# A change to a kernel

A Trainium2 kernel in raw Bass. Each change is traced through the code before it is run; then its result is given, and at the end why.

## The inputs

From the reference program:

~~~python
D_MODEL = 1024
BATCH = 1
SEQ = 128
DEPTH = 2
DEC_BATCH = 1
DEC_SEQ = 512
PAST_LEN = 128
GRID_W = 64
N_MIXERS = 2
N_ATTN_LAYERS = (DEPTH + N_MIXERS - 1) // N_MIXERS
N_POOL_LAYERS = DEPTH // N_MIXERS
N_HEADS = 8
N_KV_HEADS = 2
HEAD_DIM = 128
GROUP = N_HEADS // N_KV_HEADS
QKV_DIM = (N_HEADS + 2 * N_KV_HEADS) * HEAD_DIM
ROPE_AXIS_DIM = HEAD_DIM // 2
ROPE_THETA = 10000.0
Q_BLOCK = 128
POOL_WINDOWS = (2, 4, 8, 16)
N_POOL_GROUPS = 4
POOL_GROUP_DIM = D_MODEL // N_POOL_GROUPS
PEER_HEADS = 8
PEER_N_KEYS = 128
PEER_N_EXPERTS = PEER_N_KEYS * PEER_N_KEYS
PEER_TOPK = 16
PEER_QUERY_DIM = 256
PEER_HALF = PEER_QUERY_DIM // 2
PEER_BLOCK = 128
EPS = 1e-6
kernel_name = "hybrid_dit_gqa_pool_peer_step"
_drawn_inputs = setup_inputs
def setup_inputs(seed: int = 0) -> dict:
    key = jax.random.key(seed)
    ks = jax.random.split(key, 24)
    f32 = jnp.float32
    nrm = lambda k, shp: jax.random.normal(k, shp, f32)
    return {
        "x_prompt": nrm(ks[0], (BATCH, SEQ, D_MODEL)),
        "x_sample": nrm(ks[1], (DEC_BATCH, DEC_SEQ, D_MODEL)),
        "cache_k": nrm(ks[2], (DEC_BATCH, N_ATTN_LAYERS, PAST_LEN, N_KV_HEADS, HEAD_DIM)),
        "cache_v": nrm(ks[3], (DEC_BATCH, N_ATTN_LAYERS, PAST_LEN, N_KV_HEADS, HEAD_DIM)),
        "c": nrm(ks[4], (DEC_BATCH, D_MODEL)),
        "c_ctx": nrm(ks[5], (D_MODEL,)),
        "ada_w": nrm(ks[6], (DEPTH, D_MODEL, 6 * D_MODEL)) * (0.5 * D_MODEL ** -0.5),
        "ada_b": nrm(ks[7], (DEPTH, 6 * D_MODEL)) * 0.02,
        "norm_mix_g": 1.0 + 0.1 * nrm(ks[8], (DEPTH, D_MODEL)),
        "norm_ffn_g": 1.0 + 0.1 * nrm(ks[9], (DEPTH, D_MODEL)),
        "final_norm_g": 1.0 + 0.1 * nrm(ks[10], (D_MODEL,)),
        "attn_w_qkv": nrm(ks[11], (N_ATTN_LAYERS, D_MODEL, QKV_DIM)) * D_MODEL ** -0.5,
        "attn_q_norm_g": 1.0 + 0.1 * nrm(ks[12], (N_ATTN_LAYERS, HEAD_DIM)),
        "attn_k_norm_g": 1.0 + 0.1 * nrm(ks[13], (N_ATTN_LAYERS, HEAD_DIM)),
        "attn_w_o": nrm(ks[14], (N_ATTN_LAYERS, N_HEADS * HEAD_DIM, D_MODEL)) * (N_HEADS * HEAD_DIM) ** -0.5,
        "pool_w": nrm(ks[15], (N_POOL_LAYERS, N_POOL_GROUPS, POOL_GROUP_DIM, POOL_GROUP_DIM)) * POOL_GROUP_DIM ** -0.5,
        "pool_scale": 1.0 + 0.1 * nrm(ks[16], (N_POOL_LAYERS, D_MODEL)),
        "peer_wq": nrm(ks[17], (DEPTH, D_MODEL, PEER_HEADS * PEER_QUERY_DIM)) * D_MODEL ** -0.5,
        "peer_keys": nrm(ks[18], (DEPTH, PEER_HEADS, 2, PEER_N_KEYS, PEER_HALF)) * PEER_HALF ** -0.5,
        "peer_u": nrm(ks[19], (DEPTH, PEER_N_EXPERTS, D_MODEL)) * D_MODEL ** -0.5,
        "peer_v": nrm(ks[20], (DEPTH, PEER_N_EXPERTS, D_MODEL)),
    }
def setup_inputs(seed=0):
    import zlib
    import numpy as np
    out = dict(_drawn_inputs(seed))
    spreads = {}
    factors = {'attn_q_norm_g': 2.679}
    for name, (base, spread) in spreads.items():
        noise = np.random.default_rng([zlib.crc32(name.encode()), seed]).standard_normal(out[name].shape)
        drawn = base * np.exp(spread * noise) if base else spread * noise
        out[name] = __import__('jax').numpy.asarray(drawn.astype(out[name].dtype))
    for name, factor in factors.items():
        out[name] = (out[name] * factor).astype(out[name].dtype)
    return out
~~~

## The kernel

This version passes the check below. Parts that the changes do not touch are left out, as marked.

~~~python
from contextlib import ExitStack
import numpy as np
import concourse.bass as bass
from concourse import mybir
ALU = mybir.AluOpType
ACT = mybir.ActivationFunctionType
AX = mybir.AxisListType
F32 = mybir.dt.float32
U32 = mybir.dt.uint32
P = 128
D = 1024
K = D // P
DEPTH = 2
TS, TP = 512, 128
T = TS + TP
TILES = T // P
SEGS = ((0, TS), (TS, T))
NH, NKV, HD = 8, 2, 128
KT = (P + TS) // P
SCALE = HD ** -0.5
EPS = 1e-6
WINDOWS = (2, 4, 8, 16)
PH, NKEY, TOPK = 8, 128, 16
HP = 2 * PH
BLOCKS = ((0, 1, 16), (1, 2, 8), (3, 4, 4), (7, 9, 2))
CANDS = sum(n * w for _, n, w in BLOCKS)
NCAND = CANDS - 1
NE = NKEY * NKEY
CH = 512
NADA = 6 * D // CH
NMIX = 2 * D // CH
PAD = 8
PW = PAD + TS + 2 * PAD + TP + PAD
PSEG = ((PAD, PAD + TS), (3 * PAD + TS, 3 * PAD + T))
LOWEST = -3.0e38
GT = 2
DT = TILES - GT
TD = DT * P
NG = GT * P
RING = 8
GROUP = 8
GROUPS = NKEY // GROUP
ITERS = GROUPS // 2
ROWS = NG // ITERS
PER = ROWS // GROUP
PAIRS = NKEY // 2
XCUT = 4
XK = K // XCUT
TB = 64
HOT = 4
SLOTS = 4
HALF = PH // 2
TH = T // 2
QG = NH // 2
UNITS = 2 * TILES
CHUNKS = 4 * TILES
SCR = 3
F32R = mybir.dt.float32r
O_C = 0
O_B = O_C + 2 * K
O_G = O_B + DEPTH * 6 * K
O_H = O_G + 5 * K
O_PS = O_H + 2
N_SMALL = O_PS + K
C_ID, C_ONE, C_ROT, C_IO, C_SEL = 0, P, 2 * P, 3 * P, 4 * P
C_TH = C_SEL + 2
C_RT = C_TH + TOPK
N_RT = sum(w - 1 for w in WINDOWS)
N_CONST = C_RT + N_RT
CG = 4
CW = P // CG
ADA_FIRST = [(0, j) for j in range(NMIX)]
ADA_MID = [(0, j) for j in range(NMIX, 5 * D // CH)]
ADA_LATER = ([(0, j) for j in range(5 * D // CH, NADA)] + [(1, j) for j in range(3 * D // CH)],
             [(1, j) for j in range(5 * D // CH, NADA)])
EARLY = [("ada",) + a for a in ADA_FIRST[2:]]
ADA_POOL = [(1, j) for j in range(3 * D // CH, 5 * D // CH)]
def order_of_units():
    def norm(i):
        return [(("norm", i), "A"), (("ntok", i), "A"), (("nrow", i), "A")]
    def ada(some, i):
        return ([(("ada",) + some[i], "A")] if i < len(some) else []) + ([(("adat",) + some[i - 1], "A")] if i else [])
    first = lambda kind, j: ((kind,) + ADA_FIRST[j], "M")
    o = [first("ada", 0), first("ada", 1), first("adat", 0), (("norm", 0), "A"), first("ada", 2), (("ntok", 0), "A"),
# ... lines 85 to 118 left out
def chunk_at(t, p):
    return p if t % 2 == 0 else 3 - p
def place_of(t, j):
    return chunk_at(t, j)
def half_at(t, p):
    return p if t % 2 == 0 else 1 - p
def route_order(L):
    late = [("ada",) + a for a in ADA_LATER[L]]
    done = []
    def next_ada():
        unit = late[len(done)]
        done.append(unit)
        return [unit] + ([("adat",) + done[-2][1:]] if len(done) > 1 else [])
    def queries(t, some):
        return [("wq", L, t, chunk_at(t, p)) for p in some]
    o = queries(0, range(4)) + queries(1, range(4))
# ... lines 135 to 147 left out
def build(nc, ins, outs):
    xT_d, small_d, const_d, trig_d, ck_d, cv_d, ada_d, qkv_d, wo_d, pw_d, wq_d, keys_d, u_d, v_d, uT_d, vP_d = ins
    y_d, nk_d, nv_d = outs
    ORDER = order_of_units()
    A, Dn, Tn, Mn, Nn = {}, {}, {}, {}, {}
    BEFORE, R, R_END = {}, {}, {}
# ... lines 154 to 167 left out
    STORES, LAST_LOAD, SHARED = {}, {}, {}
# ... lines 169 to 188 left out
    CN = {c[0]: n for n, c in enumerate(chunks)}
    for unit, first_use in SHARED.items():
        CN[unit] = CN[first_use]
    with ExitStack() as ctx:
        def sb(name, shape, dt=F32, where=None):
            return (where or ctx).enter_context(nc.sbuf_tensor(name, shape, dt))
        def sem(name):
            return ctx.enter_context(nc.semaphore(name))
        bankA = [ctx.enter_context(nc.psum_tensor(f"bankA{i}", [P, 1024], F32)) for i in range(2)]
        bankD = [ctx.enter_context(nc.psum_tensor(f"bankD{i}", [P, 1024], F32)) for i in range(2)]
        gates_d = nc.dram_tensor("gates_scratch", [TD // TB, P, NKEY, TB], F32).ap()
# ... lines 200 to 218 left out
        ident = const[:, C_ID:C_ID + P]
# ... lines 220 to 224 left out
        with ExitStack() as front:
# ... lines 226 to 236 left out
                prob = sb("prob", [P, 2, KT * P], where=att)
# ... lines 238 to 249 left out
            QT, OT = qT[:, 0:NH, :], qT[:, NH:2 * NH, :]
# ... lines 251 to 253 left out
            def split_pair(flat, b):
                pair = flat[:, b * 2 * D:(b + 1) * 2 * D]
                return pair[:, 0:D], pair[:, D:2 * D]
# ... lines 257 to 334 left out
        t_free = sem("t_free")
# ... lines 336 to 352 left out
        pth_ready = sem("pth_ready")
# ... lines 354 to 414 left out
        NSPLIT = NH + NKV + 2
        QFIRST = NKV + 2
        def split_chunk(u):
            if u < QFIRST:
                return CN[("qkv", 2)]
            if u < NSPLIT:
                return CN[("qkv", (u - QFIRST) // 4)]
            return CN[("wo", (u - NSPLIT) // 4)]
        def split_source(u):
            w = wch[:, split_chunk(u) % 2, :].rearrange("p (k n) -> p k n", n=CH)
            if NKV <= u < QFIRST:
                k0 = (u - NKV) * (K // 2)
                return w[:, k0:k0 + K // 2, NKV * HD:CH]
            return w[:, :, u % 4 * P:(u % 4 + 1) * P]
        def split_parts(u):
            some = vw_split if NKV <= u < QFIRST else pw_split if u < NSPLIT else ow_split
            n = NKV * HD if NKV <= u < QFIRST else P
            return [part.rearrange("p (k n) -> p k n", n=n) for part in some[u % 2]]
        def turned_head(n):
            return bankD[0][:, n % 2 * 512:n % 2 * 512 + TS]
        def of_unit(table, n):
            h, t = divmod(n, TILES)
            i = t * QG + h % QG
            return table[:, h // QG, i:i + 1]
        def split_of(head):
            return head - NH if head >= NH else QFIRST + head
        @block.sync
        def _(sp):
            def source(name):
                if name[0] == "ada":
                    return ada_d[name[1], name[2]]
                if name[0] == "qkv":
                    return qkv_d[name[1]]
                if name[0] == "wo":
                    return wo_d[name[1]]
                if name[0] == "wq":
                    return wq_d[name[1], name[3]]
                return pw_d
            def store_gates(L, t):
                for half in range(2):
                    n = (L * DT + t) * 2 + half
                    sp.wait_ge(g_out, (n + 1) * (TB // HOT) + 2)
                    sp.dma_start(gates_d[2 * t + half], gbuf[:, half, :, :]).then_inc(stored[half], 16)
            def load_u(L, p, slot):
                sp.dma_start(uraw[:, slot, :], uT_d[L, bass.ds(p, 1)].rearrange("o p n -> (o p) n")
                             ).then_inc(uraw_ready[slot], 16)
            def load_v(L, p, slot):
                sp.dma_start(vraw[:, slot, :], vP_d[L, bass.ds(p, 1)].rearrange("o p n -> (o p) n")
                             ).then_inc(vraw_ready[slot], 16)
            def load_gates(e, slot):
                sp.dma_start(wflat[:, slot * ngp:(slot + 1) * ngp].rearrange("p (b n) -> p b n", n=4 * TB),
                             gates_d[:, :, bass.ds(e, 4), :].rearrange("b p i t -> p b (i t)")
                             ).then_inc(gp_ready[slot], 16)
            def expert_loads(L):
                def group(g, last=False):
                    for p in range(GROUP // 2):
                        q = g * GROUP + (2 * p + L * NKEY)
                        if not (last and p >= 2):
                            sp.wait_ge(ul_ready, q + (2 + 2))
                            load_u(L, g * (GROUP // 2) + (p + 2), p % 2)
                            sp.wait_ge(vl_ready, q + (2 + 2))
                            load_v(L, g * (GROUP // 2) + (p + 2), p % 2)
                        if p % 2 and not last:
                            sp.wait_ge(wm_ready, q + (2 + 4))
                            load_gates(g * GROUP + (2 * p + 6), p // 2)
# ... lines 480 to 494 left out
            for n, (name, last) in enumerate(chunks):
# ... lines 496 to 528 left out
                if n in LAST_LOAD:
                    L = LAST_LOAD[n]
# ... lines 531 to 539 left out
        def _(pool):
            pool.sem_inc(hotg_ready, 1)
            for u in range(QFIRST):
                pool.wait_ge(whi_ready, u + 1)
                hi, lo = split_parts(u)
                pool.tensor_tensor(lo, split_source(u), hi.bitcast(F32), ALU.subtract).then_inc(wlo_first, 1)
            for L in range(DEPTH):
                if L == 1:
# ... lines 548 to 573 left out
                def scale_hot(t):
                    pool.wait_ge(pickT_ready, t + 1 + L * DT)
                    with pool.Fori(0, P // HOT // SLOTS) as k:
                        for b in range(SLOTS):
                            pool.wait_ge(hot_ready, (t + L * DT) * (P // HOT) + k * SLOTS + (b + 1))
                            pool.sem_inc(pool_passed, 1)
                            t0 = k * SLOTS * HOT + b * HOT
                            pool.tensor_tensor(
                                hot[:, b, 0, :, :], hot[:, b, 0, :, :],
                                pickT[:, 2, bass.ds(t0, HOT)].unsqueeze(2).to_broadcast([P, HOT, P]),
                                ALU.mult).then_inc(hotg_ready, 1)
                def gather(table, slot, g):
                    pool.indirect_dma_start(
                        out=row_buf[slot], out_offset=None, in_=table.rearrange("l e d -> (l e) d"),
                        in_offset=bass.IndirectOffsetOnAxis(ap=idxc[:, g % 2, slot:slot + 1], axis=0),
                    ).then_inc(row_ready[slot], 16)
                def gather_ring(table, i, it, g):
                    pool.wait_ge(rows_free, it * ROWS + (g * RING + 1))
                    rows_of = bass.ds(i * ROWS + g * RING, RING) if not isinstance(i, int) else slice(
                        i * ROWS + g * RING, i * ROWS + (g + 1) * RING)
                    pool.tensor_copy(idxc[:, g % 2, :], idx[:, rows_of]).then_inc(idx_copied, 1)
                    pool.wait_ge(idx_copied, it * (ROWS // RING) + (g + 1))
                    pool.sem_inc(pool_passed, 1)
                    for j in range(RING):
                        pool.wait_ge(rows_free, it * ROWS + (g * RING + j + 1))
                        pool.sem_inc(pool_passed, 1)
                        gather(table, j, g)
# ... lines 601 to 618 left out
        def _(act):
# ... lines 620 to 623 left out
            def turn_and_score(u):
                L = u // CHUNKS
                act.wait_ge(qT_full, u + 1)
                act.copy(qTt[:, :], turned[L]).then_inc(qT_copied, 1)
                if u >= SCR:
                    act.wait_ge(sc_used, u - SCR + 1)
                act.wait_ge(sc_full, u + 1)
                act.copy(sc[:, u % SCR, :, :], scored[L].rearrange("p (c n) -> p c n", n=NKEY)).then_inc(sc_copied, 1)
            def exponent(L, t):
                act.wait_ge(gexp_in, L * TILES + t + 1)
                act.activation(gt[:, t % 2, :], gt[:, t % 2, :], ACT.Exp).then_inc(gexp_out, 1)
            def keep_gates(L, t):
                for half in range(2):
                    n0 = ((L * DT + t) * 2 + half) * (TB // HOT)
                    act.wait_ge(stored[half], 16 * (L * DT + t + 1))
                    with act.Fori(0, TB // HOT // 2) as k:
                        for b in range(2):
                            act.wait_ge(g_full, k * 2 + (n0 + b + 1 + SLOTS))
                            act.copy(gbuf[:, half, :, bass.ds(k * 2 * HOT + b * HOT, HOT)],
                                     bankD[1][:, b * 512:(b + 1) * 512].rearrange("p (t i) -> p i t", i=NKEY)
                                     ).then_inc(g_out, 1)
            def route(L):
                waiting = None
                for name in route_order(L):
                    kind = name[0]
                    if kind == "wq":
# ... lines 650 to 654 left out
                        act.wait_ge(r_full, n + 1)
                        act.copy(qtok[:, :], ring[L][n % 2]).then_inc(r_free, 1)
                        waiting = (L * TILES + name[2]) * 4 + place_of(name[2], name[3])
                        continue
                    if kind == "picks":
                        continue
                    if kind == "ada":
                        n = R[name]
                        act.wait_ge(r_full, n + 1)
                        act.copy(adar[:, name[2] % 2, :], ring[L][n % 2]).then_inc(r_free, 1)
                    elif kind == "adat":
                        n = R[name]
                        act.wait_ge(r_full, n + 1)
                        j = name[2]
                        act.copy(mod[:, name[1], j // 2, 4 * (j % 2):4 * (j % 2) + 4, :],
                                 ring[L][n % 2][:, 0:8].rearrange("p (m c) -> p m c", c=2)).then_inc(r_free, 1)
                    if waiting is not None:
# ... lines 672 to 676 left out
                    elif kind == "htok":
                        act.wait_ge(stored[1], 16 * ((L + 1) * DT + 1))
                        act.copy(hh[:, :, :], hT[:, :, 0:TD]).then_inc(split_h, 1)
                        for j in range(GT):
                            act.wait_ge(htok_full, L * GT + j + 1)
                            act.copy(htok[:, j, :], htok_bank[L][j][:, :]).then_inc(htok_ready, 1)
                exponent(L, TILES - 1)
            def experts(L):
                def split_u(q, b, c, n):
                    act.wait_ge(a_done, q + 1)
                    act.sem_inc(act_passed, 1)
                    act.wait_ge(uraw_ready[b], n * 16 + 16)
                    act.copy(uh[:, c, :], uraw[:, b, c * D:(c + 1) * D]).then_inc(uh_ready, 1)
                def group(g, last=False):
                    for c in range(GROUP):
# ... lines 692 to 700 left out
                        act.wait_ge(vraw_ready[b], n * 16 + 16)
                        act.copy(vh[:, c % 2, :], vraw[:, b, c % 2 * D:(c % 2 + 1) * D]).then_inc(vh_ready, 1)
                        act.wait_ge(wm_ready, q + 5)
                        act.copy(wh[:, c % 2, :], wt[:, c % 2, :]).then_inc(wh_ready, 1)
                        if not (last and c >= GROUP - 2):
                            split_u(q + 2, 1 - b, c % 2, n + b)
# ... lines 707 to 717 left out
                act.wait_ge(v_done, (L + 1) * NKEY + 2)
                act.copy(ytok[:, 0, :], ybank[0][:, :]).then_inc(yt_act, 1)
                act.copy(ytok[:, 2, :], ybank[2][:, :]).then_inc(yt_act, 1)
            def split_weight(u):
                n = split_chunk(u)
                act.wait_ge(chunk_ready[n % 2], 16 * (n // 2 + 1))
                act.copy(split_parts(u)[0], split_source(u)).then_inc(whi_ready, 1)
            def shift(i):
                L, half = divmod(i, 2)
                for k in range(K):
                    act.wait_ge(scaled, i * K + k + 1)
                    dst = [hhi[:, k, a:b] for a, b in SEGS] if i == 0 else [pads[:, k, q0:q1] if i == 2 else hT[:, k, a:b] for (a, b), (q0, q1) in zip(SEGS, PSEG)]
                    for c, (a, b) in enumerate(SEGS):
                        last = act.activation(dst[c], hT[:, k, a:b], ACT.Identity,
                                              bias=mod[:, L, 3 * half, k, c:c + 1])
                    last.then_inc(h_ready, 1)
                if i:
                    act.sem_inc(a_free, 1)
            act.sem_inc(gelu_ready, 2)
            act.sem_inc(g_out, 2)
            for name, cls in ORDER:
                kind = name[0]
                if kind == "experts":
                    route(name[1])
                    experts(name[1])
                if kind == "wo" and name[1] < K - 2:
                    act.wait_ge(d_full, Dn[name] + 1)
                    split_weight(NSPLIT + name[1] + 2)
                if cls == "T" and name[1] % TILES < TILES - 1:
                    h, t = divmod(name[1], TILES)
                    if t == 0 and h >= 2:
                        act.wait_ge(m_full, Mn[("pv", h - 2)] + 1)
                    act.wait_ge(t_full, Tn[name] + 1)
                    act.copy(PTh[:, h % 2, :, t * P:(t + 1) * P],
                             bankD[0][:, 0:KT * P].rearrange("p (j q) -> p j q", q=P)).then_inc(pth_ready, 1)
                if cls not in ("A", "M"):
                    continue
                n = (Mn if cls == "M" else A)[name]
                bank = bankD[1] if cls == "M" else bankA[n % 2]
                if kind == "norm":
                    i = name[1]
                    if i == 0:
                        act.wait_ge(step, 1)
                    act.activation(actg[:, 0:1], epsb[:, 0:1], ACT.Sqrt)
                    for k in range(K):
                        if i == 0:
                            act.wait_ge(x_ready[k // XK], 16)
                        if i in (1, 3):
                            act.wait_ge(d_free, Dn[("wo", k) if i == 1 else ("pool", k | 1)] + 1)
                        elif i:
                            act.wait_ge(d_free, Dn[("ob", i // 2 - 1, k)] + 1)
                        act.activation(sq[:, k, :], xT[:, k, :], ACT.Square).then_inc(sq_ready, 1)
                    act.wait_ge(a_full, n + 1)
                    act.copy(std[:, :], bank[:, 0:T]).then_inc(a_free, 1)
                    continue
                if kind == "nrow":
                    if name[1] < 4:
                        shift(name[1])
                    continue
                if kind == "score":
                    act.wait_ge(negmax_ready, name[1] + 1)
                    if name[1] >= 2:
                        act.wait_ge(t_full, Tn[("pt", name[1] - 2)] + 1)
                act.wait_ge(m_full if cls == "M" else a_full, n + 1)
                free = m_free if cls == "M" else a_free
                if kind == "ada":
                    act.copy(adar[:, name[2] % 2, :], bank[:, 0:CH]).then_inc(free, 1)
                elif kind == "adat":
                    L, j = name[1:]
                    act.copy(mod[:, L, j // 2, 4 * (j % 2):4 * (j % 2) + 4, :],
                             bank[:, 0:8].rearrange("p (m c) -> p m c", c=2)).then_inc(free, 1)
                    if name[1:] == ADA_FIRST[-1]:
# ... lines 790 to 794 left out
                elif kind == "qsum":
                    act.copy(std[:, :], bank[:, 0:T]).then_inc(m_free, 1)
                elif kind == "qtok":
                    act.activation(rq[:, name[1], :], bank[:, 0:TILES * QG], ACT.Sqrt, bias=epsb[:, 0:1],
# ... lines 799 to 815 left out
                elif kind == "proj":
                    b = name[1] % 2
                    halves = bank[:, :].rearrange("p (s n) -> p s n", n=512)[:, :, 0:TH]
                    act.activation(hsq[:, b, :].rearrange("p (s n) -> p s n", n=TH), halves, ACT.Square
                                   ).then_inc(hsq_ready, 1)
                    act.copy(qraw[:, b, :].rearrange("p (s n) -> p s n", n=TH), halves).then_inc(a_free, 1)
                    split_weight(QFIRST + name[1] - NH)
                elif kind == "hsum":
# ... lines 824 to 828 left out
                elif kind == "v":
                    dst = vA[:, 1 + name[1], :] if name[1] < TILES - 1 else vP[:, :]
                    act.copy(dst, bank[:, 0:NKV * HD]).then_inc(a_free, 1)
                elif kind == "score":
                    b = name[1] % 2
                    w = KT * P if name[1] % TILES < TILES - 1 else P
                    if name[1] == 0:
                        act.wait_ge(att_in, 48)
                        act.wait_ge(a_free, A[("v", TILES - 1)] + 1)
                        act.copy(vhi, vA[:, :, :]).then_inc(vhi_ready, 1)
                    act.activation(prob[:, b, 0:w], bank[:, 0:w], ACT.Exp, bias=smx[:, b, 1:2],
                                   scale=of_unit(rq, name[1]), accum_out=smx[:, b, 2:3]).then_inc(a_free, 1)
                elif kind == "pv":
                    act.copy(OT[:, name[1], :], bank[:, 0:T]).then_inc(m_free, 1)
                    act.wait_ge(m_free, n + 1)
                    act.copy(ohi[:, name[1], :], OT[:, name[1], :]).then_inc(ohi_ready, 1)
                    if name[1] == NH - 2:
                        act.wait_ge(rope_done, NH + NKV)
# ... lines 847 to 849 left out
        def _(v):
            steps = [0]
            def then(ins):
                steps[0] += 1
                ins.then_inc(step, 1)
                v.wait_ge(step, steps[0])
            def mark(ins):
                steps[0] += 1
                ins.then_inc(step, 1)
                return steps[0]
            def modulation(L, j0, j1, norms):
                bias = small[:, O_B + L * 6 * K:O_B + (L + 1) * 6 * K].rearrange("p (j k) -> p j k", j=6)
                last = ("adat", L, j1 * D // CH - 1)
# ... lines 863 to 878 left out
            def norm(i):
# ... lines 880 to 893 left out
                for k in range(K):
                    for c, (a, b) in enumerate(((0, T),) if i == 4 else SEGS):
                        gain = small[:, O_G + 4 * K + k:O_G + 4 * K + k + 1] if i == 4 else amod[:, L, n, k, c:c + 1]
                        last = v.scalar_tensor_tensor(out=hT[:, k, a:b], in0=xT[:, k, a:b], scalar=gain,
                                                      in1=row[:, a:b], op0=ALU.mult, op1=ALU.mult)
                    last.then_inc(y_ready if i == 4 else scaled, 1)
                if i == 0:
                    for k in range(K):
                        v.wait_ge(h_ready, k + 1)
                        for c, (a, b) in enumerate(SEGS):
                            last = v.scalar_tensor_tensor(out=hlo[:, k, a:b], in0=hT[:, k, a:b],
                                                          scalar=mod[:, 0, 0, k, c:c + 1], in1=hhi[:, k, a:b].bitcast(F32),
                                                          op0=ALU.add, op1=ALU.subtract)
                        last.then_inc(hlo_ready, 1)
            def weight_rest(u):
                v.wait_ge(whi_ready, u + 1)
                hi, lo = split_parts(u)
                v.tensor_tensor(lo, split_source(u), hi.bitcast(F32), ALU.subtract).then_inc(wlo_ready, 1)
            def head_rest(h):
                v.wait_ge(ohi_ready, h + 1)
                v.tensor_tensor(olo[:, h, :], OT[:, h, :], ohi[:, h, :].bitcast(F32), ALU.subtract).then_inc(olo_ready, 1)
            def update(name, m, gate_of, segs=SEGS, halves=False):
                n = Dn[name]
                v.wait_ge(d_full, n + 1)
                for a, b in segs:
                    c = 0 if a < TS else 1
                    o = 512 - TH if halves and a >= TH else 0
                    last = v.scalar_tensor_tensor(out=xT[:, m, a:b], in0=bankD[n % 2][:, a + o:b + o],
                                                  scalar=mod[:, gate_of[0], gate_of[1], m, c:c + 1],
                                                  in1=xT[:, m, a:b], op0=ALU.mult, op1=ALU.add)
                last.then_inc(d_free, 1)
            def attention():
                v.wait_ge(att_in, 48)
                def key_norm(j):
                    v.wait_ge(a_free, A[("hsum", NH + j)] + 1)
                    then(v.reciprocal(hstd[:, j, :], hstd[:, j, :]))
                    g = small[:, O_H + 1:O_H + 2]
                    v.scalar_tensor_tensor(out=kP[:, j, :], in0=qraw[:, j, TS:T], scalar=g, in1=hstd[:, j, TS:T],
                                           op0=ALU.mult, op1=ALU.mult)
                    v.scalar_tensor_tensor(out=qn[:, j, 0:TS], in0=qraw[:, j, 0:TS], scalar=g, in1=hstd[:, j, 0:TS],
                                           op0=ALU.mult, op1=ALU.mult).then_inc(kn_ready, 1)
                def rotary(head):
# ... lines 936 to 946 left out
                    v.wait_ge(d_free, n + 1)
                    dst = QT[:, head, 0:TS] if head < NH else kA[:, head - NH, P:KT * P]
                    v.tensor_tensor(dst, ropes[:, 0, :], ropes[:, 1, :], ALU.add).then_inc(rope_done, 1)
                def query_factors(g):
                    v.wait_ge(m_free, Mn[("qtok", g)] + 1)
                    then(v.reciprocal(rq[:, g, :], rq[:, g, :]))
                    then(v.tensor_scalar(rqn[:, g, :], rq[:, g, :], -SCALE, None, ALU.mult))
                    then(v.tensor_scalar(rq[:, g, :], rq[:, g, :], SCALE, None, ALU.mult))
                for j in range(NKV):
                    key_norm(j)
                    weight_rest(QFIRST + j)
                for j in range(NKV):
                    rotary(NH + j)
                for h in range(NH):
                    if h < NH - 2:
                        weight_rest(QFIRST + 2 + h)
                    rotary(h)
                for g in range(2):
                    query_factors(g)
                def row_max(n):
                    w = KT * P if n % TILES < TILES - 1 else P
                    u = A[("score", n)]
                    if n >= 2:
                        v.wait_ge(prob_ready, n - 1)
                    v.wait_ge(a_full, u + 1)
                    then(v.tensor_reduce(smx[:, n % 2, 0:1], bankA[u % 2][:, 0:w], AX.X, ALU.max))
                    v.tensor_scalar(smx[:, n % 2, 1:2], smx[:, n % 2, 0:1], of_unit(rqn, n), None, ALU.mult
                                    ).then_inc(negmax_ready, 1)
                def normalise(n):
                    w = KT * P if n % TILES < TILES - 1 else P
                    v.wait_ge(a_free, A[("score", n)] + 1)
                    then(v.reciprocal(smx[:, n % 2, 3:4], smx[:, n % 2, 2:3]))
                    v.tensor_scalar(prob[:, n % 2, 0:w], prob[:, n % 2, 0:w], smx[:, n % 2, 3:4], None, ALU.mult
                                    ).then_inc(prob_ready, 1)
                def keep_transposed(n):
                    h, t = divmod(n, TILES)
                    if t == 0 and h >= 2:
                        v.wait_ge(m_full, Mn[("pv", h - 2)] + 1)
                    v.wait_ge(t_full, Tn[("pt", n)] + 1)
                    if t < TILES - 1:
                        v.wait_ge(pth_ready, h * (TILES - 1) + t + 1)
                        v.tensor_tensor(PTl[:, h % 2, :, t * P:(t + 1) * P],
                                        bankD[0][:, 0:KT * P].rearrange("p (j q) -> p j q", q=P),
                                        PTh[:, h % 2, :, t * P:(t + 1) * P].bitcast(F32), ALU.subtract).then_inc(t_free, 1)
                    else:
                        v.tensor_copy(PTp[:, h % 2, :], bankD[0][:, 0:P]).then_inc(t_free, 1)
                for n in range(NH * TILES + 2):
                    if n < NH * TILES:
                        row_max(n)
                    if n == 2:
                        v.wait_ge(vhi_ready, 1)
                        v.tensor_tensor(vlo, vA[:, 0:KT - 1, :], vhi[:, 0:KT - 1, :].bitcast(F32), ALU.subtract)
                        v.tensor_tensor(vlast[:, :], vA[:, KT - 1, :], vhi[:, KT - 1, :].bitcast(F32), ALU.subtract
                                        ).then_inc(vlo_ready, 1)
                    if 1 <= n <= NH * TILES:
                        normalise(n - 1)
                    if n >= 2:
                        keep_transposed(n - 2)
                    if n % TILES == TILES - 1 and n // TILES >= 1:
                        head_rest(n // TILES - 1)
                weight_rest(NSPLIT)
                weight_rest(NSPLIT + 1)
                head_rest(NH - 1)
                modulation(0, 2, 5, (1,))
                for m in range(K):
                    update(("wo", m), m, (0, 2), ((0, TH), (TH, TS), (TS, T)), True)
                    if m < K - 2:
                        weight_rest(NSPLIT + m + 2)
            def pooling():
                v.wait_ge(pads_zeroed, 1)
                edge = C_RT
                for j, win in enumerate(WINDOWS):
                    half = win // 2
                    v.wait_ge(h_ready, 2 * K + 2 * j + 2)
                    if j:
                        v.wait_ge(pooled_ready, j)
                    centre = pads[:, 2 * j:2 * j + 2, :]
# ... lines 1024 to 1036 left out
                    edge += win - 1
                    for c, (a, b) in enumerate(SEGS):
                        q0, q1 = PSEG[c]
                        last = v.scalar_tensor_tensor(out=sq[:, 2 * j:2 * j + 2, a:b], in0=cur[:, :, q0 - half:q1 - half],
                                                      scalar=1.0 / win, in1=centre[:, :, q0:q1],
                                                      op0=ALU.mult, op1=ALU.subtract)
                    last.then_inc(pooled_ready, 1)
                    if j:
# ... lines 1045 to 1048 left out
            def routing(L):
                by_tile = lambda x: x[:, :].rearrange("p (s t) -> p t s", t=GT)
                heads = lambda x: x.rearrange("p (h k) -> p h k", k=TOPK)
                def search(t, p):
# ... lines 1053 to 1055 left out
                    found = [0] * 8
                    for some in ((0,), (1,)) if t == 0 and p == 0 else ((0, 1),):
                        sets = [(4 * j + i, j, i, i % 2, 2 * half_at(t, j) + i // 2) for j in some for i in range(4)]
                        seen, left = {}, {}
                        for n, j, i, c, h in sets:
# ... lines 1061 to 1150 left out
                def share(t):
                    g3 = heads(gt[:, t % 2, :])
                    out = g3 if t < DT else heads(by_tile(gate)[:, t - DT, :])
                    v.tensor_tensor(out, g3, gsum.unsqueeze(2).to_broadcast([P, PH, TOPK]), ALU.mult
                                    ).then_inc(routed, 1)
                def normalise(t):
                    v.wait_ge(gexp_out, L * TILES + t + 1)
                    then(v.tensor_reduce(gsum, heads(gt[:, t % 2, :]), AX.X, ALU.add))
                    then(v.reciprocal(gsum, gsum))
                    share(t)
                def row_numbers(t):
                    i1, i2 = i12[:, t % 2, 0, :], i12[:, t % 2, 1, :]
                    v.wait_ge(mask_done, L * UNITS + 2 * t + 2)
                    v.scalar_tensor_tensor(out=by_tile(idx)[:, t - DT, :], in0=i1, scalar=float(NKEY), in1=i2,
                                           op0=ALU.mult, op1=ALU.add).then_inc(idx_ready, 1)
# ... lines 1166 to 1206 left out
            def experts(L):
                def split_u(q, b, c):
                    v.wait_ge(uh_ready, q + 1)
                    v.tensor_tensor(ul[:, c, :], uraw[:, b, c * D:(c + 1) * D], uh[:, c, :].bitcast(F32), ALU.subtract
                                    ).then_inc(ul_ready, 1)
                def u_row(g, r):
                    n = (g + L * 2 * ITERS) * (ROWS // RING) + r // RING
                    v.wait_ge(row_ready[r % RING], n * 16 + 16)
                    v.tensor_tensor_reduce(out=row_buf[r % RING], in0=row_buf[r % RING], in1=htok[:, r % GT, :],
                                           scale=1.0, scalar=0.0, op0=ALU.mult, op1=ALU.add,
                                           accum_out=a8[:, r:r + 1]).then_inc(rows_free, 1)
                def v_row(g, r):
                    it = g - ITERS + (L * 2 + 1) * ITERS
                    v.wait_ge(row_ready[r % RING], (it * (ROWS // RING) + r // RING) * 16 + 16)
                    v.wait_ge(rows_free, it * ROWS + (RING + r - 1))
                    v.scalar_tensor_tensor(out=acc[:, r % GT, :], in0=row_buf[r % RING], scalar=a8[:, r:r + 1],
                                           in1=acc[:, r % GT, :], op0=ALU.mult, op1=ALU.add).then_inc(rows_free, 1)
                def group(g, row, last=False):
                    for c in range(GROUP):
# ... lines 1226 to 1232 left out
                        v.tensor_tensor(vl[:, c % 2, :], vraw[:, b, c % 2 * D:(c % 2 + 1) * D],
                                        vh[:, c % 2, :].bitcast(F32), ALU.subtract).then_inc(vl_ready, 1)
                        v.wait_ge(wh_ready, q + 1)
                        v.tensor_tensor(wl[:, c % 2, :], wt[:, c % 2, :], wh[:, c % 2, :].bitcast(F32), ALU.subtract
# ... lines 1237 to 1260 left out
                def v_group(g, last=False):
                    it = g - ITERS + (L * 2 + 1) * ITERS
                    v.wait_ge(rows_free, it * ROWS + RING)
                    i0 = (g - ITERS) * ROWS
                    v.tensor_copy(a8[:, :], actg[:, i0:i0 + ROWS] if last else actg[:, bass.ds(i0, ROWS)]
                                  ).then_inc(step, 1)
                    v.wait_ge(step, g - ITERS + (steps[0] + 1))
                    v.sem_inc(dve_passed, 1)
                    group(g, v_row, last)
# ... lines 1270 to 1304 left out
        def _(pe):
            def chunk(name, cols=CH):
                if name[1:] in ADA_POOL[:-1]:
                    i = ADA_POOL.index(name[1:])
                    pe.wait_ge(adap_ready[i], 16)
                    return adap[:, i, :].rearrange("p (k n) -> p k n", n=cols)
                if name in EARLY:
                    i = EARLY.index(name)
                    pe.wait_ge(early_ready[i], 16)
                    return early_buf[i].rearrange("p (k n) -> p k n", n=cols)
                n = CN[name]
                pe.wait_ge(chunk_ready[n % 2], 16 * (n // 2 + 1))
                return wch[:, n % 2, :].rearrange("p (k n) -> p k n", n=cols)
            def unit_at(u):
                L, t, p = u // CHUNKS, u % CHUNKS // 4, u % 4
                return ("wq", L, t, chunk_at(t, p))
            def keep_warm(n):
                for i in range(n):
                    pe.matmul(bankD[1][:, 512:1024], ident, const[:, 0:512], start=True, stop=True)
            def turn(u):
                L = u // CHUNKS
                pe.wait_ge(r_free, R[unit_at(u)] + 1)
                if u:
                    pe.wait_ge(qT_copied, u)
                for i in range(4):
                    last = pe.transpose(turned[L][:, i * P:(i + 1) * P], qtok[:, i * P:(i + 1) * P], ident)
                last.then_inc(qT_full, 1)
            def score(u):
                L = u // CHUNKS
                pe.wait_ge(keys_ready, 16 * (L + 1))
                pe.wait_ge(qT_copied, u + 1)
                if u:
                    pe.wait_ge(sc_copied, u)
                for i in range(4):
                    last = pe.matmul(scored[L][:, i * P:(i + 1) * P], qTt[:, i * P:(i + 1) * P],
                                     keys[:, 4 * unit_at(u)[3] + i, :],
                                     start=True, stop=True)
                last.then_inc(sc_full, 1)
            def gates(L, t):
                with pe.Fori(0, P // HOT // SLOTS) as k:
                    for b in range(SLOTS):
                        n = k * SLOTS + ((L * DT + t) * (P // HOT) + b)
                        pe.wait_ge(g_out, n + 1)
                        pe.wait_ge(hotg_ready, n + 2)
                        o = b % 2 * 512
                        for j in range(HOT):
                            last = pe.matmul(bankD[1][:, o + j * P:o + (j + 1) * P],
                                             hot[:, b, 1, j, :], hot[:, b, 0, j, :], start=True, stop=True)
                        last.then_inc(g_full, 1)
            def picks(L, t):
                if t == 0:
                    pe.wait_ge(d_free, Dn[("wo", K - 1) if L == 0 else ("pool", K - 1)] + 1)
                pe.wait_ge(routed, L * TILES + t + 1)
                pe.wait_ge(mask_done, L * UNITS + 2 * t + 2)
                if L * DT + t:
                    pe.wait_ge(pickT_ready, L * DT + t)
                pe.transpose(bankD[0][:, 0:P], i12[:, t % 2, 0, :], ident)
                pe.transpose(bankD[0][:, P:2 * P], i12[:, t % 2, 1, :], ident)
                pe.transpose(bankD[0][:, 2 * P:3 * P], gt[:, t % 2, :], ident).then_inc(pickT_full, 1)
            def route(L):
                waiting = None
# ... lines 1366 to 1417 left out
                def scan(q, c):
                    pe.wait_ge(gelu_ready, q + 1)
                    pe.wait_ge(ul_ready, q + 3)
                    for k in range(K):
                        hi, lo = uh[:, c, k * P:(k + 1) * P], ul[:, c, k * P:(k + 1) * P]
                        pe.matmul(abank[c], hi, hh[:, k, :], start=k == 0, stop=False)
                        pe.matmul(abank[c], hi, hl[:, k, :], start=False, stop=False)
                        last = pe.matmul(abank[c], lo, hh[:, k, :], start=False, stop=k == K - 1)
                    last.then_inc(a_done, 1)
                def spread(q, c, first, final):
                    pe.wait_ge(vl_ready, q + 3)
                    pe.wait_ge(wl_ready, q + 3)
                    for t in range(DT):
                        hi, lo = wh[:, c, t * P:(t + 1) * P], wl[:, c, t * P:(t + 1) * P]
                        for a in range(0, D, 512):
                            y = ybank[t][:, a:a + 512]
                            pe.matmul(y, hi, vh[:, c, a:a + 512], start=first, stop=False)
                            pe.matmul(y, hi, vl[:, c, a:a + 512], start=False, stop=False)
                            last = pe.matmul(y, lo, vh[:, c, a:a + 512], start=False, stop=final)
                    last.then_inc(v_done, 1)
                def group(g, first=False, last=False):
                    for c in range(GROUP):
                        q = g * GROUP + (c + L * NKEY)
                        if not (last and c == GROUP - 1):
                            scan(q + 1, (c + 1) % 2)
                        spread(q, c % 2, first and c == 0, last and c == GROUP - 1)
# ... lines 1444 to 1471 left out
            def high_part(c, bank):
                u = split_of(c)
                pe.wait_ge(whi_ready, u + 1)
                pe.wait_ge(wlo_ready, u - QFIRST + 1)
                hi, lo = split_parts(u)
                for k in range(K):
                    for w, first in ((hi, k == 0), (lo, False)):
                        for i in range(2):
                            pe.matmul(bank[:, i * 512:i * 512 + TH], w[:, k, :], hhi[:, k, i * TH:(i + 1) * TH],
                                      start=first, stop=False)
            def low_part(c, bank):
                hi = split_parts(split_of(c))[0]
                for k in range(K):
                    if c == NH:
                        pe.wait_ge(hlo_ready, k + 1)
                    for i in range(2):
                        last = pe.matmul(bank[:, i * 512:i * 512 + TH], hi[:, k, :], hlo[:, k, i * TH:(i + 1) * TH],
                                         start=False, stop=k == K - 1)
                return last
# ... lines 1491 to 1493 left out
            for name, cls in ORDER:
# ... lines 1495 to 1504 left out
                if cls == "T" and n:
                    pe.wait_ge(t_free, n)
                if cls == "M" and n:
                    pe.wait_ge(m_free, n)
# ... lines 1509 to 1540 left out
                elif kind == "nrow":
                    pe.wait_ge(rstd_ready, name[1] + 1)
                    for t in range(TILES):
                        last = pe.matmul(bank[:, t * P:(t + 1) * P], rstd[:, t:t + 1].to_broadcast([P, P]), ident,
                                         start=True, stop=True)
                elif kind == "proj":
# ... lines 1547 to 1564 left out
                elif kind == "qtok":
                    pe.wait_ge(m_free, Mn[("qsum", name[1])] + 1)
                    for t in range(TILES):
                        last = pe.matmul(bank[:, t * QG:(t + 1) * QG], std[:, t * P:(t + 1) * P], ident[:, 0:P:CW],
                                         start=True, stop=True)
                elif kind == "rot":
# ... lines 1571 to 1574 left out
                        pe.wait_ge(kn_ready, head - NH + 1)
                    last = pe.matmul(turned_head(n), rotp, qn[:, head % 2, 0:TS], start=True, stop=True)
                elif kind == "v":
                    t = name[1]
                    y = bank[:, 0:NKV * HD]
                    for k in range(K):
                        u = NKV + k // (K // 2)
                        if t == 0:
                            pe.wait_ge(whi_ready, u + 1)
                            pe.wait_ge(wlo_first, u + 1)
                        hi, lo = [part[:, k % (K // 2), :] for part in split_parts(u)]
                        tok = slice(t * P, (t + 1) * P)
                        pe.matmul(y, hhi[:, k, tok], hi, start=k == 0, stop=False)
                        pe.matmul(y, hhi[:, k, tok], lo, start=False, stop=False)
                        last = pe.matmul(y, hlo[:, k, tok], hi, start=False, stop=k == K - 1)
                elif kind == "score":
                    h, t = divmod(name[1], TILES)
                    if t == 0:
                        pe.wait_ge(rope_done, NKV + h + 1)
                    if name[1] == 0:
                        pe.wait_ge(att_in, 48)
                    kv = h // (NH // NKV)
                    q = QT[:, h, t * P:(t + 1) * P]
                    if t < TILES - 1:
                        pe.matmul(bank[:, 0:512], q, kA[:, kv, 0:512], start=True, stop=True)
                        last = pe.matmul(bank[:, 512:KT * P], q, kA[:, kv, 512:KT * P], start=True, stop=True)
                    else:
                        last = pe.matmul(bank[:, 0:P], q, kP[:, kv, :], start=True, stop=True)
                elif kind == "pt":
                    if name[1] == 0:
                        pe.wait_ge(d_free, Dn[("rot", NH - 1)] + 1)
                    pe.wait_ge(prob_ready, name[1] + 1)
                    for j in range(KT if name[1] % TILES < TILES - 1 else 1):
                        last = pe.transpose(bank[:, j * P:(j + 1) * P], prob[:, name[1] % 2, j * P:(j + 1) * P], ident)
                elif kind == "pv":
                    h = name[1]
                    kv = h // (NH // NKV)
                    pe.wait_ge(t_free, Tn[("pt", h * TILES + TILES - 1)] + 1)
                    pe.wait_ge(a_free, A[("v", TILES - 1)] + 1)
                    pe.wait_ge(vlo_ready, 1)
                    for j in range(KT):
                        cols = slice(kv * HD, (kv + 1) * HD)
                        pe.matmul(bank[:, 0:TS], vhi[:, j, cols], PTh[:, h % 2, j, :], start=j == 0, stop=False)
                        pe.matmul(bank[:, 0:TS], vhi[:, j, cols], PTl[:, h % 2, j, :], start=False, stop=False)
                        rest = vlo[:, j, cols] if j < KT - 1 else vlast[:, cols]
                        pe.matmul(bank[:, 0:TS], rest, PTh[:, h % 2, j, :], start=False, stop=j == KT - 1)
                    last = pe.matmul(bank[:, TS:T], vP[:, kv * HD:(kv + 1) * HD], PTp[:, h % 2, :], start=True, stop=True)
                elif kind == "wo":
                    m = name[1]
                    u = NSPLIT + m
                    pe.wait_ge(whi_ready, u + 1)
                    pe.wait_ge(wlo_ready, u - QFIRST + 1)
                    hi, lo = split_parts(u)
                    for h in range(NH):
                        if m == 0:
                            pe.wait_ge(ohi_ready, h + 1)
                        for w, first in ((hi, h == 0), (lo, False)):
                            for i in range(2):
                                pe.matmul(bank[:, i * 512:i * 512 + TH], w[:, h, :], ohi[:, h, i * TH:(i + 1) * TH],
                                          start=first, stop=False)
                        if m == 0:
                            pe.wait_ge(olo_ready, h + 1)
                        for i in range(2):
                            last = pe.matmul(bank[:, i * 512:i * 512 + TH], hi[:, h, :], olo[:, h, i * TH:(i + 1) * TH],
                                             start=False, stop=h == NH - 1)
                elif kind == "ob":
                    L, m = name[1:]
# ... lines 1642 to 1645 left out
                    for t in range(TILES):
                        src = ytok[:, t, m * P:(m + 1) * P] if t < DT else acc[:, t - DT, m * P:(m + 1) * P]
                        last = pe.transpose(bank[:, t * P:(t + 1) * P], src, ident)
                elif kind == "pool":
                    m = name[1]
# ... lines 1651 to 1688 left out
def kernel(x_prompt, x_sample, cache_k, cache_v, c, c_ctx, ada_w, ada_b, norm_mix_g, norm_ffn_g,
# ... lines 1690 to 1721 left out
    in_aps = [nc.dram_tensor("in_" + n, a.shape, F32, kind="ExternalInput").ap() for n, a in ins.items()]
    out_aps = [nc.dram_tensor("out_" + n, s, F32, kind="ExternalOutput").ap() for n, s in outs.items()]
# ... lines 1724 to 1730 left out
~~~

## The check

Each version is built for the chip and then run in the instruction-level simulator with its race detector on. The run must end, and the outputs must be finite and agree with the reference within bounds. A version can fail by a data race, a semaphore race, a deadlock, NaN or inf, wrong values, a read of memory that it has not written, or a refusal by the build. The simulator fills memory that was never written with NaN and refuses most reads of bytes that still belong to an earlier tile.

## Change 1, to the kernel above

~~~diff
--- before.py
+++ after.py
@@ -17,6 +17,7 @@
 SEGS = ((0, TS), (TS, T))
 NH, NKV, HD = 8, 2, 128
 KT = (P + TS) // P
+PTCUT = ((0, 3), (3, KT))
 SCALE = HD ** -0.5
 EPS = 1e-6
 WINDOWS = (2, 4, 8, 16)
@@ -748,8 +749,9 @@
                     if t == 0 and h >= 2:
                         act.wait_ge(m_full, Mn[("pv", h - 2)] + 1)
                     act.wait_ge(t_full, Tn[name] + 1)
-                    act.copy(PTh[:, h % 2, :, t * P:(t + 1) * P],
-                             bankD[0][:, 0:KT * P].rearrange("p (j q) -> p j q", q=P)).then_inc(pth_ready, 1)
+                    for j0, j1 in PTCUT:
+                        act.copy(PTh[:, h % 2, j0:j1, t * P:(t + 1) * P],
+                                 bankD[0][:, j0 * P:j1 * P].rearrange("p (j q) -> p j q", q=P)).then_inc(pth_ready, 1)
                 if cls not in ("A", "M"):
                     continue
                 n = (Mn if cls == "M" else A)[name]
@@ -984,10 +986,13 @@
                         v.wait_ge(m_full, Mn[("pv", h - 2)] + 1)
                     v.wait_ge(t_full, Tn[("pt", n)] + 1)
                     if t < TILES - 1:
-                        v.wait_ge(pth_ready, h * (TILES - 1) + t + 1)
-                        v.tensor_tensor(PTl[:, h % 2, :, t * P:(t + 1) * P],
-                                        bankD[0][:, 0:KT * P].rearrange("p (j q) -> p j q", q=P),
-                                        PTh[:, h % 2, :, t * P:(t + 1) * P].bitcast(F32), ALU.subtract).then_inc(t_free, 1)
+                        for i, (j0, j1) in enumerate(PTCUT):
+                            v.wait_ge(pth_ready, (h * (TILES - 1) + t) * 2 + i + 1)
+                            some = PTh[:, h % 2, j0:j1, t * P:(t + 1) * P].bitcast(F32)
+                            last = v.tensor_tensor(PTl[:, h % 2, j0:j1, t * P:(t + 1) * P],
+                                                   bankD[0][:, j0 * P:j1 * P].rearrange("p (j q) -> p j q", q=P),
+                                                   some, ALU.subtract)
+                        last.then_inc(t_free, 1)
                     else:
                         v.tensor_copy(PTp[:, h % 2, :], bankD[0][:, 0:P]).then_inc(t_free, 1)
                 for n in range(NH * TILES + 2):
~~~

### Trace

1. The diff, hunk by hunk.
- Hunk 1 adds `PTCUT = ((0, 3), (3, KT))`. With `KT = (P + TS) // P` = 5 the cuts are key blocks 0..2 and 3..4.
- Hunk 2, ScalarE: the one copy from `bankD[0][:, 0:KT * P]` into `PTh` becomes two copies. They read `bankD[0][:, 0:384]` and `bankD[0][:, 384:640]`, and each increments `pth_ready`.
- Hunk 3, VectorE `keep_transposed`: the one subtract into `PTl` becomes two. Each has its own wait on `pth_ready`, and `t_free` is incremented on the last only. It touches `bankD[0]`, `PTh`, `PTl`, `pth_ready` and `t_free`.

2. Shapes and coverage. For (0,3) the source `bankD[0][:, 0:384]` rearranged with q=128 is [128,3,128], and the destination `PTh[:, h % 2, 0:3, t*128:(t+1)*128]` is [128,3,128]. For (3,5) the source is columns 384:640, [128,2,128], against `PTh[:, h % 2, 3:5, ...]`, also [128,2,128]. The two pieces together cover j = 0..4, so every byte of `PTh` and `PTl` that `pv` reads with `for j in range(KT)` is still written. Each subtract has one PSUM input and one SBUF input, all starting at partition 0, at fp32 offsets that are whole elements. Shapes and operands are legal.

3. Counts of `pth_ready`. ScalarE copies only when `name[1] % TILES < TILES - 1`, so for t = 0..3 of each head, and each such unit now adds 2. The wait is `(h * (TILES - 1) + t) * 2 + i + 1`, with TILES = 5.
- n=0 (h=0, t=0): waits 1 and 2. The copies bring the count to 1 and 2.
- n=1 (t=1): waits 3 and 4.
- n=4 (t=4): no copy and no wait, the `PTp` branch runs.
- n=5 (h=1, t=0): waits 9 and 10, after 4 earlier units × 2 = 8.
- n=38 (h=7, t=3): waits 63 and 64. The total is 32 units × 2 = 64.

Every wait is met by exactly the copy of its own piece. The Trainium skill, PSUM — Partial Sum Buffer, states that the ScalarE queue is strict FIFO, and only ScalarE increments this semaphore in the printed lines. Does any printed line besides `keep_transposed` wait on `pth_ready`? None does. Parts of `attention` and of the ScalarE body are left out, so other users cannot be excluded from the text. On the printed lines there is no hang and no ambiguous wait.

4. `t_free` and the next transposes. The count is unchanged: one increment per unit, from `last.then_inc(t_free, 1)` or from the `PTp` copy. TensorE runs `pe.wait_ge(t_free, n)` before the transposes of unit n overwrite `bankD[0][:, j * P:(j + 1) * P]`. Can those writes overtake a ScalarE read of unit n−1? The last subtract waits for `pth_ready` to reach 2u+2, which is raised on completion of the second copy, and the first copy completed before the wait on 2u+1. Both reads are therefore behind `t_free`. The first subtract has no increment of its own; it precedes the second in the VectorE queue and the two write disjoint blocks of `PTl`. The write-after-read on `bankD[0]` is closed by `pe.wait_ge(t_free, n)`.

5. Readers of `PTh` and `PTl`. `pv` waits `pe.wait_ge(t_free, Tn[("pt", h * TILES + TILES - 1)] + 1)`, the `PTp` copy that follows all subtracts of head h on VectorE. The reuse of slot `h % 2` stays behind `wait_ge(m_full, Mn[("pv", h - 2)] + 1)` on both engines, placed before the new loops. The first subtract reads `PTh` blocks 0..2 while the second copy writes blocks 3..4, which are different SBUF bytes. Nothing is open here.

6. PSUM banks of the two pieces. `bankD[0]` is `[P, 1024]` fp32, 4096 bytes a partition. A bank is 2 KiB, 512 fp32 columns. The four PSUM tensors of 4 KiB add to 16 KiB, all eight banks, so each starts on a bank boundary. In `bankD[0]` columns 0:512 are its first bank and 512:1024 its second.
- Piece (0,3): columns 0:384, bytes 0..1535, first bank only.
- Piece (3,5): columns 384:640, bytes 1536..2559. Columns 384:512 lie in the first bank and 512:640 in the second.

The cut at j=3 falls at byte 1536, not at the bank edge of byte 2048. Both pieces touch the first bank, on all 128 partitions and so in all four quadrants.

7. Can ScalarE and VectorE be in that first bank together? Before the change the single wait on `pth_ready` put the whole ScalarE read of 0:640 before the whole VectorE read. That wait is gone, replaced by two. Trip n=0:
- ScalarE passes `act.wait_ge(t_full, 1)` and issues copy A (0:384), then copy B (384:640). No wait stands between them.
- A completes and `pth_ready` becomes 1.
- VectorE passes `v.wait_ge(pth_ready, 1)` and starts the first subtract, which reads columns 0:384.
- Copy B is next on ScalarE and reads 384:512 first, in the same bank.

Does a line order copy B against the first subtract? Copy B has no wait on any VectorE semaphore; `t_free` is raised only after the second subtract and ScalarE does not wait on it here. The first subtract waits for count 1, which says nothing of B. No chain runs in either direction. Both become ready at the same event, the completion of A.

8. Is a read beside a read, at different columns, a conflict? The Trainium skill, PSUM — Partial Sum Buffer, states that two engines in one bank and quadrant at once raise `PSUM_COLLISION`, that a ScalarE read with a VectorE read is included, that disjoint columns of the bank still collide, and that guarding must go by bank and quadrant, not by address. Copy B and the first subtract match that case. The kernel is raw Bass with hand-placed semaphores, and the printed lines hold no other guard. The missing order repeats for all 32 units with t < 4.

9. The remaining pair. The second subtract reads 384:640 after `pth_ready` reaches 2u+2, when both copies are done. The next ScalarE copy from `bankD[0]` waits on `t_full`, which follows `t_free`. That pair is ordered. No tensor is added, so space is unchanged.

10. Weighing. Shapes, coverage, semaphore counts and the TensorE hand-over all close. One fault stands: copy B and the first subtract read the first bank of `bankD[0]` with nothing ordering them, from unit n=0 onward. The lack of an order holds on every schedule, though whether the two reads overlap in time depends on the timing of the engines. The values in the simulator would be right if the pair went unreported, since both accesses only read; that is the room left for a pass. The forecast is a failure by a PSUM bank conflict between ScalarE and VectorE at the first `keep_transposed`.

Verdict before the run: it fails with a data race (chance of passing: 17 in 100).

### Result

The version failed with a data race.

~~~text
PsumBankConflict: PSUM bank conflict (core 0): DVE READ(bankD0) and the earlier Activation READ(bankD0) both use PSUM bank 4, partitions 0-31, and nothing orders them: the earlier instruction is Activation instruction #93 and engine DVE is only synchronized with Activation instructions through #92.
Prior Instruction I-2324 : ACT TensorCopy out=[dt.float32r@hhi_set+1536:[[5120, 128], [512, 2], [1, 128]]] in=[dt.float32@bankD0_set+384:[[1024, 128], [1, 256]]]  update:S[pth_ready]++1
Current Instruction I-4641 : DVE TensorTensor wait:S[pth_ready]>=1 out=[dt.float32r@hlo_set:[[5120, 128], [512, 3], [1, 128]]] in=[dt.float32@bankD0_set:[[1024, 128], [1, 384]], dt.float32@hhi_set:[[5120, 128], [512, 3], [1, 128]]] op=AluOpType.subtract 
~~~

## Trying a fix

Steps 6 to 8 found this fault: Activation #93 is copy B, reading `bankD0_set+384`, and the DVE subtract waiting for `pth_ready` >= 1 reads from column 0, both in PSUM bank 4. The cut can fall at column 512, which is j = 4.

~~~diff
--- before.py
+++ after.py
@@ -18,5 +18,5 @@
 NH, NKV, HD = 8, 2, 128
 KT = (P + TS) // P
-PTCUT = ((0, 3), (3, KT))
+PTCUT = ((0, 4), (4, KT))
 SCALE = HD ** -0.5
 EPS = 1e-6
~~~

The pieces become columns 0:512 and 512:640, one bank each. Copy B and the first subtract then use different banks, and the second subtract still waits for both copies. All five key blocks stay covered and the counts still end at 64. The remaining risk is a `pth_ready` user in left-out lines, or an objection to the first subtract having no increment, although other printed loops mark only their last instruction. Chance of passing: 93 in 100.

The patched version passed the check.

The pass confirms that cutting at column 512 removes the conflict in the simulator, though the patched version was not run on a chip. The patch cures the fault and adds no wait: the second copy and the first subtract may still overlap, now in different banks. It gives up the 3-and-2 split for 4 and 1. Making the first subtract wait for both copies would also do, at the cost of that overlap.

## Why change 1 failed

The rule that decides the case comes from the Trainium skill, PSUM — Partial Sum Buffer: two engines in one bank and quadrant collide, a read against a read and disjoint columns included. Before the change, one wait on `pth_ready` put the whole ScalarE read ahead of the whole VectorE read.

A chip would be harmed wherever the two reads overlap in time: that page reports `PSUM_COLLISION`, status 1004, and mostly wrong data for colliding readers.

The trace in hindsight. Steps 6 to 8 decided it, and their finding that nothing orders copy B against the first subtract holds. The last sentence of step 7 goes too far: the completion of A releases the subtract through `pth_ready`, while copy B has no wait of its own and only stands behind A in the ScalarE queue. Step 3 left other waiters on `pth_ready` to left-out lines; the patched version keeps the same counts and passes. Step 4 took `bank` as `bankD[0]` for the `pt` units from lines left out. Step 6 inferred bank alignment from the 16 KiB total; bank 4 in the message agrees with it. The result settles the doubt in step 10: the checker reports a read beside a read.

To carry over. When two engines access one PSUM tensor, by reads or by writes, and the accesses are split into pieces with a wait per piece, compute the banks of each piece (512 fp32 columns a bank) and check that pieces which nothing orders on the two engines share no bank and quadrant.
